# A change to a kernel

A Trainium2 kernel in raw Bass for eight cores. Each change is traced through the code before it is run; then its result is given, and at the end why.

## The inputs

From the reference program:

~~~python
D_MODEL = 1024
BATCH = 8
SEQ = 4096
DEPTH = 2
DEC_BATCH = 8
DEC_SEQ = 64
PAST_LEN = 1024
Q_BLOCK = 128
FOX_HEADS = 8
FOX_HEAD_DIM = 64
FOX_DIM = FOX_HEADS * FOX_HEAD_DIM
CONV_DIM = 512
CONV_WIDTH = 3
GMLP_CHUNK = 128
GMLP_GROUPS = 8
GMLP_DIM = D_MODEL
GMLP_GROUP_DIM = GMLP_DIM // GMLP_GROUPS
MEM_LEN = 256
MEM_HEADS = 4
MEM_HEAD_DIM = 128
MEM_DIM = MEM_HEADS * MEM_HEAD_DIM
D_FF = ((8 * D_MODEL + 3 * 256 - 1) // (3 * 256)) * 256
N_EVEN = (DEPTH + 1) // 2
N_ODD = DEPTH // 2
DEEPNORM_ALPHA = (2 * DEPTH) ** 0.25
DEEPNORM_BETA = (8 * DEPTH) ** -0.25
LN_EPS = 1e-5
EVEN_SPLITS = (FOX_DIM, 2 * FOX_DIM, 3 * FOX_DIM, 3 * FOX_DIM + FOX_HEADS,
               3 * FOX_DIM + FOX_HEADS + CONV_DIM, 3 * FOX_DIM + FOX_HEADS + 2 * CONV_DIM)
EVEN_IN_DIM = 3 * FOX_DIM + FOX_HEADS + 3 * CONV_DIM
def setup_inputs(seed: int = 0) -> dict:
    key = jax.random.key(seed)
    ks = iter(jax.random.split(key, 40))
    nrm = lambda shape, s=1.0: jax.random.normal(next(ks), shape, jnp.float32) * s
    d = D_MODEL
    return {
        'x_prompt': nrm((BATCH, SEQ, d)),
        'x_sample': nrm((DEC_BATCH, DEC_SEQ, d)),
        'cache_fox_k': nrm((N_EVEN, DEC_BATCH, PAST_LEN, FOX_HEADS, FOX_HEAD_DIM)),
        'cache_fox_v': nrm((N_EVEN, DEC_BATCH, PAST_LEN, FOX_HEADS, FOX_HEAD_DIM)),
        'cache_fox_logf': jax.nn.log_sigmoid(nrm((N_EVEN, DEC_BATCH, PAST_LEN, FOX_HEADS)) + 2.5),
        'state_conv': nrm((N_EVEN, DEC_BATCH, CONV_WIDTH - 1, CONV_DIM), 0.5),
        'cache_mem_k': nrm((DEPTH, DEC_BATCH, MEM_LEN, MEM_HEADS, MEM_HEAD_DIM)),
        'cache_mem_v': nrm((DEPTH, DEC_BATCH, MEM_LEN, MEM_HEADS, MEM_HEAD_DIM)),
        'mem_prompt': nrm((BATCH, MEM_LEN, d)),
        'w_in_even': nrm((N_EVEN, d, EVEN_IN_DIM), d ** -0.5),
        'b_forget': jax.random.uniform(next(ks), (N_EVEN, FOX_HEADS), jnp.float32, 1.0, 4.0),
        'conv_w': nrm((N_EVEN, CONV_WIDTH, CONV_DIM), CONV_WIDTH ** -0.5),
        'w_out_even': nrm((N_EVEN, FOX_DIM + CONV_DIM, d), (FOX_DIM + CONV_DIM) ** -0.5 * DEEPNORM_BETA),
        'w_in_odd': nrm((N_ODD, d, 2 * GMLP_DIM), d ** -0.5),
        'b_in_odd': nrm((N_ODD, 2 * GMLP_DIM), 0.02),
        'gmlp_norm_g': 1.0 + nrm((N_ODD, GMLP_DIM), 0.02),
        'gmlp_norm_b': nrm((N_ODD, GMLP_DIM), 0.02),
        'gmlp_w_s': nrm((N_ODD, GMLP_GROUPS, GMLP_CHUNK, GMLP_CHUNK), GMLP_CHUNK ** -0.5),
        'gmlp_b_s': 1.0 + nrm((N_ODD, GMLP_GROUPS, GMLP_CHUNK), 0.02),
        'w_out_odd': nrm((N_ODD, GMLP_DIM, d), GMLP_DIM ** -0.5 * DEEPNORM_BETA),
        'mem_w_q': nrm((DEPTH, d, MEM_DIM), d ** -0.5),
        'mem_w_k': nrm((DEPTH, d, MEM_DIM), d ** -0.5),
        'mem_w_v': nrm((DEPTH, d, MEM_DIM), d ** -0.5),
        'mem_w_o': nrm((DEPTH, MEM_DIM, d), MEM_DIM ** -0.5 * DEEPNORM_BETA),
        'ffn_w_gate': nrm((DEPTH, d, D_FF), d ** -0.5),
        'ffn_w_up': nrm((DEPTH, d, D_FF), d ** -0.5),
        'ffn_w_down': nrm((DEPTH, D_FF, d), D_FF ** -0.5 * DEEPNORM_BETA),
        'ln_g': 1.0 + nrm((DEPTH, 3, d), 0.02),
        'ln_b': nrm((DEPTH, 3, d), 0.02),
    }
~~~

## The kernel

This version passes the check below. Parts that the changes do not touch are left out, as marked.

~~~python
import contextlib
from dataclasses import dataclass
import numpy as np
import concourse.bass as bass
import concourse.mybir as mybir
from concourse.bass_utils import run_bass_kernel_spmd
F32 = mybir.dt.float32
BF16 = mybir.dt.bfloat16
AF = mybir.ActivationFunctionType
ALU = mybir.AluOpType
NTILE = 8
SMP = 8
# ... lines 13 to 27 left out
        self.at = {}
# ... lines 29 to 32 left out
        self.at[sem, key] = self.n[sem]
        return by
class Lane:
# ... lines 36 to 41 left out
    def wait_ge(self, sem, key):
        if not self.counts.known:
            return
        v = self.counts.known[sem, key]
        if v > self.seen.get(sem, 0):
            self.seen[sem] = v
            self.e.wait_ge(self.sems[sem], v)
    def done(self, key):
        return self.sems[self.name], self.counts.mark(self.name, key, 1)
# ... lines 51 to 53 left out
class Norm:
# ... lines 55 to 59 left out
    mu: object
    var: object
    rstd: object
# ... lines 63 to 72 left out
def fill_of(t):
# ... lines 74 to 76 left out
    out += [(('st', t, 0), 2, 3), (('ap', t, 0), 0, 0)]
    for h in range(4):
        out += [(('mq', t, h, 0), 4, 11 if h == 0 else 0), (('mq', t, h, 1), 4, 0)]
    for h in range(4):
        out += [(('sm', t, h), 2, 2 if h == 0 else 4), (('om', t, h), 4, 4)]
    for m in range(8):
        out.append((('mo', t, m), 4, 4 if m == 0 else 0))
    out += [(('st', t, 1), 2, 3), (('ap', t, 1), 0, 0), (('sp', t), 0, 0)]
    return out
def spread(pieces, n):
    n = n - 9
    gaps = sum(p[2] for p in pieces)
    work = sum(p[1] for p in pieces)
    gscale = min(1.0, 0.6 * n / max(gaps, 1))
    left = n - gaps * gscale
    at, pos = {}, 0.0
    for stage, w, g in pieces:
        pos += g * gscale
        at.setdefault(6 + min(int(pos), n - 1), []).append(stage)
        pos += w * left / work
    return at
def attention_order():
    steps = [(t, c, b) for t in range(NTILE) for c in range(4) for b in range(4 * t + 4)]
    out = [('bias', 0), ('aug', 0, 0), ('aug', 0, 1), ('aug', 0, 2), ('aug', 0, 3)]
    out += [('qt', 0, c) for c in range(4)] + [('cv', 0), ('x', 0)]
    places, n0 = {}, 0
    for g, (t, c, b) in enumerate(steps):
        if c == 0 and b == 0:
# ... lines 105 to 111 left out
            if t + 1 < NTILE:
                out.append(('cv', t + 1))
        if b == 0 and c == 1 and t + 1 < NTILE:
            out.append(('bias', t + 1))
# ... lines 116 to 119 left out
        out.append(('S', g))
        for stage in places.get(g - n0, ()):
            out.append(stage)
            if stage[0] == 'sp':
                out.append(('x', stage[1] + 1 if stage[1] < 6 else SMP if stage[1] == 6 else 7))
        if g >= 2:
            out.append(('PV', g - 2))
    out += [('PV', len(steps) - 2), ('PV', len(steps) - 1), ('free',)]
    out += [p[0] for p in fill_of(7)]
    return steps, out
STEPS, ATT = attention_order()
# ... lines 131 to 189 stand in the diff
def build_once(known):
    nc = bass.Bass("TRN2", target_bir_lowering=False)
    din = lambda name, shape: nc.dram_tensor(name, list(shape), F32, kind="ExternalInput").ap()
    dout = lambda name, shape: nc.dram_tensor(name, list(shape), F32, kind="ExternalOutput").ap()
# ... lines 194 to 214 left out
    with es:
# ... lines 216 to 281 left out
        norm2 = Norm((view(192000, (384,), F32), view(193536, (384,), F32)), view(195072, (384,), F32), view(196608, (384,), F32),
# ... lines 283 to 298 left out
        xbm = view(182272, (8, 512), BF16)
        norm3 = Norm((view(190464, (512,), F32), view(192512, (512,), F32)), view(194560, (512,), F32), view(196608, (512,), F32),
# ... lines 301 to 306 left out
        lng = lambda l, k, c: colsA[:, (l * 3 + k) * 8 + c:(l * 3 + k) * 8 + c + 1]
        lnb = lambda l, k, c: colsA[:, 48 + (l * 3 + k) * 8 + c:48 + (l * 3 + k) * 8 + c + 1]
# ... lines 309 to 313 left out
        wide = lambda a, k, n: a[:, 0:n].unsqueeze(1).to_broadcast([128, k, n])
# ... lines 315 to 322 left out
        def tensor_program(pe):
# ... lines 324 to 368 left out
            for i, t in enumerate(ORDER):
                tok0, n = cols_of(t)
                nsub = 1 if t == SMP else 4
                sw = 64 if t == SMP else 128
                nxt = [] if i + 1 == len(ORDER) else [0] if ORDER[i + 1] == SMP else [0, 1, 2, 3]
                xb = xba[i % 2]
# ... lines 375 to 452 left out
            for it in ATT:
# ... lines 454 to 484 left out
                elif kind == 'wo':
                    _, t, m, part = it
# ... lines 487 to 500 left out
                elif kind == 'st':
                    _, t, k = it
                    moments((t, 0, k), cols_of(t)[1], norm1, FILL)
                elif kind == 'mq':
                    _, t, h, part = it
# ... lines 506 to 513 left out
                elif kind == 'sm':
                    _, t, h = it
# ... lines 516 to 522 left out
                elif kind == 'om':
                    _, t, h = it
# ... lines 525 to 535 left out
                elif kind == 'mo':
                    _, t, m = it
# ... lines 538 to 556 left out
                elif kind == 'mem':
                    _, part, l = it
# ... lines 559 to 624 left out
            for it in GMLP:
# ... lines 626 to 631 left out
                nsub = 1 if t == SMP else 4
# ... lines 633 to 646 left out
                elif kind == 'mix':
                    g = it[2]
                    ps = rotate(six, ('mix', t, g), ('dve', ('tg', t, g)))
                    for s in range(nsub):
                        pe.wait_ge('dve', ('vn', t, s))
                        last = mm(ps[:, s * 128:s * 128 + sw], lhsT=VN[0:sw, s, g * 128:(g + 1) * 128], rhs=wsT[0:sw, g, 0:sw], start=True, stop=True)
                    last.then_inc(*pe.done(('mix', t, g)))
# ... lines 654 to 661 left out
                elif kind == 'st':
                    moments((t, 1, it[2]), n, norm3, (6, 7))
                elif kind == 'mq':
# ... lines 665 to 667 left out
                    for kc in range(8):
                        pe.wait_ge('act', ('xb', (t, 1, 0), kc))
                        last = mm(ps[:, 0:n], lhsT=mq1[:, kc, h * 128:(h + 1) * 128], rhs=xbm[:, kc, 0:n], start=(kc == 0), stop=(kc == 7))
                    last.then_inc(*pe.done(('qm1', t, h)))
                elif kind == 'sm':
# ... lines 673 to 679 left out
                elif kind == 'om':
# ... lines 681 to 691 left out
                elif kind == 'mo':
# ... lines 693 to 700 left out
        def scalar_program(act):
            bank = lambda key: PS[counts.bank[key]]
            run = act.e.activation
# ... lines 704 to 711 left out
            def square(ln, m, n, x, N, prior):
# ... lines 713 to 715 left out
                elif prior is not None:
                    act.wait_ge('pool', ('sum', prior))
                run(out=N.sq[m % 2][:, 0:n], in_=x[:, m, 0:n], func=AF.Square).then_inc(*act.done(('sq', ln, m)))
            def deviation(ln, n, N):
                act.wait_ge('dve', ('var', ln))
# ... lines 721 to 730 stand in the diff
                for s in subs:
                    for half in range(2):
                        act.wait_ge('pe', ('xin', t, s, half))
                        if i > 0:
                            act.wait_ge('x0s', ORDER[i - 1])
                            act.wait_ge('dve', ('xb', ORDER[i - 1], 0 if ORDER[i - 1] == SMP else 3))
# ... lines 737 to 744 left out
            for i, t in enumerate(ORDER):
                tok0, n = cols_of(t)
                nsub = 1 if t == SMP else 4
# ... lines 748 to 762 left out
                for p in ('kt', 'vt'):
                    for s in range(nsub):
                        stage((p, t, s), sw)
                evict_x(i + 1, nxt[2:4]) if nxt else None
                lt = lft[0:sw, 0:nsub, :]
                act.wait_ge('dve', ('f', t))
                run(out=lt, in_=lt, func=AF.Exp, scale=-1.0).then_inc(*act.done(('fe', t)))
                act.wait_ge('act', ('fe', t))
                run(out=lt, in_=lt, func=AF.Ln, bias=1.0).then_inc(*act.done(('fl', t)))
                for cc in range(4):
# ... lines 773 to 780 left out
                    run(out=ca[cc % 2][:, 0:n], in_=pre[cc % 2][:, 0:n], func=AF.Copy, scale=cwcol(0, cc)).then_inc(*act.done(('ca', t, cc)))
                if t == SMP:
# ... lines 783 to 786 left out
                    for h in range(8):
# ... lines 788 to 790 left out
                        run(out=sP[h % 2][:, 0:8, :], in_=sS[h % 2][:, 0:8, :], func=AF.Exp)
                        run(out=sP[h % 2][0:64, 8, :], in_=sS[h % 2][0:64, 8, :], func=AF.Exp).then_inc(*act.done(('sexp', h)))
# ... lines 793 to 796 left out
            def mem_out(key):
                j = outs[0]
                outs[0] += 1
                if j >= 4:
                    act.wait_ge(f'mo{j % 4}', j - 4)
                act.e.copy(out=mst_out[j % 4][:, :], in_=bank(key)[:, :]).then_inc(*act.done(key))
            for it in ATT:
                kind = it[0]
                if kind == 'S':
# ... lines 806 to 809 left out
                    act.wait_ge('dve', ('bias', t))
                    if g >= 4:
                        act.wait_ge('pe', ('pv', g - 4))
                    for e_ in range(2):
                        h = 2 * c + e_
                        run(out=Pb[g % 4][:, e_, qlo:512], in_=bank(('s', g, e_))[:, qlo:512], func=AF.Exp, bias=biasb[t % 2][:, b, h:h + 1],
                            scale=0.125).then_inc(*act.done(('exp', g, e_)))
                elif kind == 'st':
                    _, t, k = it
                    deviation((t, 0, k), cols_of(t)[1], norm1)
                elif kind == 'sm':
                    _, t, h = it
                    n = cols_of(t)[1]
                    for mb in range(2):
                        act.wait_ge('pe', ('sm', t, h, mb))
                        if h >= 2:
                            act.wait_ge('pe', ('om', t, h - 2))
                        run(out=PM[(h % 2) * 2 + mb][:, 0:n], in_=bank(('sm', t, h, mb))[:, 0:n], func=AF.Exp, scale=MSC).then_inc(*act.done(('pm', t, h, mb)))
# ... lines 828 to 835 left out
                elif kind == 'mem':
                    _, part, l = it
# ... lines 838 to 847 left out
            def feed_forward(l):
                ysn = [0]
                for it in FFN[l]:
# ... lines 851 to 854 left out
                    if kind == 'gu':
                        f = it[2]
                        act.wait_ge('pe', ('g', l, i, f))
                        if f >= 2:
                            act.wait_ge('dve', ('ht', l, i, f - 2))
# ... lines 860 to 869 stand in the diff
                        for half in range(2):
                            j = ysn[0]
                            ysn[0] += 1
                            act.wait_ge('pe', ('y', i, s, half))
# ... lines 874 to 882 left out
            prior = [None]
            def recip(t, h, n):
# ... lines 885 to 888 left out
                run(out=r, in_=bank(('dm1', t, h))[:, 0:n], func=AF.Ln).then_inc(*act.done(('dml', t, h)))
                act.wait_ge('act', ('dml', t, h))
                run(out=r, in_=r, func=AF.Exp, scale=-1.0).then_inc(*act.done(('rcm', t, h)))
            for it in GMLP:
                kind = it[0]
                if kind == 'free':
# ... lines 895 to 898 left out
                nsub = 1 if t == SMP else 4
                x = xTg[TAG[t] % 2]
                if kind == 'v':
# ... lines 902 to 908 stand in the diff
                    run(out=rs4[0:sw, 0:nsub], in_=rs4[0:sw, 0:nsub], func=AF.Exp, scale=-0.5).then_inc(*act.done(('vrs', t)))
                elif kind == 'u':
                    c = it[2]
                    act.wait_ge('pe', ('u', t, c))
                    run(out=UT[:, c, 0:n], in_=bank(('u', t, c))[:, 0:n], func=AF.Gelu, bias=bincol(c)).then_inc(*act.done(('u', t, c)))
                elif kind in ('wo', 'mo'):
                    ln = (t, 1, 0 if kind == 'wo' else 1)
# ... lines 916 to 931 stand in the diff
                    act.e.copy(out=QM1[:, h, 0:n], in_=bank(('qm1', t, h))[:, 0:n]).then_inc(*act.done(('qm1', t, h)))
                elif kind == 'sm':
                    h = it[2]
                    for mb in range(2):
# ... lines 936 to 938 left out
                        run(out=PM1[(h % 2) * 2 + mb][:, 0:n], in_=bank(('sm1', t, h, mb))[:, 0:n], func=AF.Exp, scale=MSC).then_inc(*act.done(('pm1', t, h, mb)))
                elif kind == 'om':
                    recip(t, it[2], n)
            feed_forward(1)
        def vector_program(dve):
            bank = lambda key: PS[counts.bank[key]]
            tt, ts, copy = dve.e.tensor_tensor, dve.e.tensor_scalar, dve.e.tensor_copy
            stt = dve.e.scalar_tensor_tensor
            def residual(ln, m, n, x):
                dve.wait_ge('pe', ('proj', ln, m))
                stt(out=x[:, m, 0:n], in0=x[:, m, 0:n], scalar=ALPHA, in1=bank(('proj', ln, m))[:, 0:n],
                    op0=ALU.mult, op1=ALU.add).then_inc(*dve.done(('res', ln, m)))
            def moments(ln, n, N):
                dve.wait_ge('pe', ('st', ln))
                copy(out=N.mu[:, 0:n], in_=bank(('mean', ln))[:, 0:n]).then_inc(*dve.done(('mu', ln)))
                dve.wait_ge('dve', ('mu', ln))
# ... lines 955 to 960 stand in the diff
                    tt(out=v, in0=v, in1=wide(N.mu, 4, n), op=ALU.subtract).then_inc(*dve.done(('sub', ln, h)))
                dve.wait_ge('act', ('rstd', ln))
                for h in range(2):
                    v = x[:, 4 * h:4 * h + 4, 0:n]
                    dve.wait_ge('dve', ('sub', ln, h))
                    tt(out=v, in0=v, in1=wide(N.rstd, 4, n), op=ALU.mult).then_inc(*dve.done(('nrm', ln, h)))
            def cast_x(i, subs):
                t = ORDER[i]
                sw = 64 if t == SMP else 128
                for s in subs:
                    dve.wait_ge('act', ('xin', t, s, 1))
                    copy(out=xba[i % 2][:, :, s * 128:s * 128 + sw], in_=xTa[:, :, s * 128:s * 128 + sw]).then_inc(*dve.done(('xb', t, s)))
            cast_x(0, (0, 1, 2, 3))
            for i, t in enumerate(ORDER):
                tok0, n = cols_of(t)
                nsub = 1 if t == SMP else 4
# ... lines 977 to 980 left out
                for s in range(nsub):
# ... lines 982 to 984 left out
                lt = lft[0:sw, 0:nsub, :]
# ... lines 986 to 988 left out
                tt(out=lt, in0=bank(('f', t))[0:sw, 0:8 * nsub].rearrange("p (a b) -> p a b", a=nsub), in1=bfb[0:sw, :].unsqueeze(1).to_broadcast([sw, nsub, 8]),
                   op=ALU.add).then_inc(*dve.done(('f', t)))
                dve.wait_ge('act', ('fl', t))
                ts(out=lnew, in0=lt, scalar1=-1.0, scalar2=None, op0=ALU.mult).then_inc(*dve.done(('lf', t)))
# ... lines 993 to 995 left out
                for cc in range(4):
# ... lines 997 to 1001 left out
                    tt(out=p[:, 2:2 + n], in0=bank(('cg', t, cc))[:, 0:n], in1=htmp[cc % 2][:, 0:n], op=ALU.mult).then_inc(*dve.done(('cg', t, cc)))
# ... lines 1003 to 1006 left out
                    stt(out=a, in0=p[:, 1:1 + n], scalar=cwcol(1, cc), in1=a, op0=ALU.mult, op1=ALU.add).then_inc(*dve.done(('c1', t, cc)))
                    dve.wait_ge('dve', ('c1', t, cc))
                    stt(out=a, in0=p[:, 2:2 + n], scalar=cwcol(2, cc), in1=a, op0=ALU.mult, op1=ALU.add).then_inc(*dve.done(('c2', t, cc)))
# ... lines 1010 to 1014 left out
                    tt(out=out, in0=bank(('bg', t, cc))[:, 0:n], in1=a, op=ALU.mult).then_inc(*dve.done(('bg', t, cc)))
                    dve.wait_ge('dve', ('bg', t, cc))
                    if cc == 0:
                        dve.wait_ge('pe', ('cum', t))
                        ps = bank(('cum', t))
                        if t == SMP:
                            for b in range(9):
# ... lines 1022 to 1024 left out
                                tt(out=carry_s[:, b + 1, :], in0=tot, in1=carry_s[:, b, :], op=ALU.add).then_inc(*dve.done(('carry', t, b)))
                            dve.wait_ge('dve', ('carry', t, 8))
                            tt(out=ctok_s[:, 0:8, :], in0=ps[:, 0:64].rearrange("p (a b) -> p a b", a=8), in1=carry_s[:, 0:8, :], op=ALU.add)
                            tt(out=ctok_s[0:64, 8, :], in0=ps[0:64, 128:136], in1=carry_s[0:64, 8, :], op=ALU.add).then_inc(*dve.done(('cum', t)))
                            dve.wait_ge('dve', ('cum', t))
                            tt(out=bias_s[:, 0:8, :], in0=wide(carry_s[:, 9, :], 8, 8), in1=ctok_s[:, 0:8, :], op=ALU.subtract)
                            tt(out=bias_s[0:64, 8, :], in0=carry_s[0:64, 9, :], in1=ctok_s[0:64, 8, :], op=ALU.subtract).then_inc(*dve.done('bias_s'))
                        else:
                            for j in range(4):
# ... lines 1034 to 1036 left out
                                tt(out=carry[:, b + 1, :], in0=ps[:, 32 + 8 * j:40 + 8 * j], in1=carry[:, b, :], op=ALU.add).then_inc(*dve.done(('carry', t, b)))
                            dve.wait_ge('dve', ('carry', t, 4 * t + 3))
                            tt(out=ctok[:, 4 * t:4 * t + 4, :], in0=four(ps[:, 0:32]), in1=carry[:, 4 * t:4 * t + 4, :], op=ALU.add).then_inc(*dve.done(('cum', t)))
# ... lines 1040 to 1078 left out
            for it in ATT:
# ... lines 1080 to 1091 left out
                elif kind == 'aug':
                    _, t, c = it
# ... lines 1094 to 1104 left out
                elif kind == 'PV':
# ... lines 1106 to 1109 left out
                    if b == 4 * t + 3:
# ... lines 1111 to 1116 left out
                        if oms:
                            dve.wait_ge('dve', ('om',) + oms[-1])
                        dve.e.reciprocal(out=Rc[:, :], in_=De[:, :]).then_inc(*dve.done(('rcp', t, c)))
                        cats.append((t, c))
                        dve.wait_ge('dve', ('rcp', t, c))
                        tt(out=cat[t % 2][:, c, :], in0=Nu[:, :], in1=Rc[:, :], op=ALU.mult).then_inc(*dve.done(('cat', t, c)))
                elif kind == 'wo' and it[3] == 1:
                    _, t, m, _ = it
                    dve.wait_ge('xt0', ('x', t))
                    residual((t, 0, 0), m, cols_of(t)[1], xTa)
                elif kind == 'mo':
                    _, t, m = it
                    if m == 0:
                        dve.wait_ge('dve', ('aff', (t, 0, 0), 7))
                        dve.wait_ge('pool', ('xb', (t, 0, 0), 1))
                    residual((t, 0, 1), m, cols_of(t)[1], xTa)
                elif kind == 'st':
                    _, t, k = it
                    moments((t, 0, k), cols_of(t)[1], norm1)
                elif kind == 'ap':
                    _, t, k = it
                    n = cols_of(t)[1]
                    ln = (t, 0, k)
                    normalize(ln, n, xTa, norm1)
                    for c in range(8):
                        dve.wait_ge('dve', ('nrm', ln, c // 4))
                        ts(out=xTa[:, c, 0:n], in0=xTa[:, c, 0:n], scalar1=lng(0, k, c), scalar2=lnb(0, k, c), op0=ALU.mult, op1=ALU.add).then_inc(*dve.done(('aff', ln, c)))
                elif kind == 'mq' and it[3] == 1:
                    _, t, h, _ = it
# ... lines 1146 to 1148 left out
                elif kind == 'om':
                    _, t, h = it
                    n = cols_of(t)[1]
                    dve.wait_ge('pe', ('om', t, h))
                    dve.wait_ge('mkd', 1)
                    dve.wait_ge('dve', ('cat',) + cats[-1])
                    if h > 0:
                        dve.wait_ge('dve', ('om', t, h - 1))
                    dve.e.reciprocal(out=Rc[:, 0:n], in_=bank(('dm', t, h))[:, 0:n]).then_inc(*dve.done(('rcm', t, h)))
                    dve.wait_ge('dve', ('rcm', t, h))
                    tt(out=OM[:, h, 0:n], in0=bank(('om', t, h))[:, 0:n], in1=Rc[:, 0:n], op=ALU.mult).then_inc(*dve.done(('om', t, h)))
                    oms.append((t, h))
# ... lines 1161 to 1166 left out
            def feed_forward(l):
                for it in FFN[l]:
# ... lines 1169 to 1172 left out
                    if kind == 'gu':
# ... lines 1174 to 1177 left out
                            dve.wait_ge('xs0', ('x1', 7))
                        tt(out=HT[:, f, 0:n], in0=bank(('u', l, i, f))[:, 0:n], in1=sg[f % 2][:, 0:n], op=ALU.mult).then_inc(*dve.done(('ht', l, i, f)))
                    elif kind == 'dn':
                        dve.wait_ge(f'xt{i % 2}', ('ffn', l, i))
# ... lines 1182 to 1189 stand in the diff
                dve.wait_ge('pe', ('rows', g // 4))
                stt(out=BS2[:, g, :], in0=bank(('rows', g // 4))[:, (g % 4) * 128:(g % 4 + 1) * 128], scalar=gnbcol(g), in1=BS2[:, g, :],
                    op0=ALU.mult, op1=ALU.add).then_inc(*dve.done(('bs2', g)))
            dve.wait_ge('bvb', 0)
            def v_moments(t, s, sw):
                for half in range(2):
                    dve.wait_ge('act', ('vg', t, s))
                    last = dve.e.bn_stats(out=bns[0:sw, s, half, :], in_=vst[s][0:sw, half * 512:(half + 1) * 512])
                last.then_inc(*dve.done(('bn', t, s)))
                dve.wait_ge('dve', ('bn', t, s))
                dve.e.bn_aggr(out=mvar[0:sw, s, :], in_=bns[0:sw, s, :, :]).then_inc(*dve.done(('vm', t, s)))
            for it in GMLP:
                kind = it[0]
                if kind == 'free':
# ... lines 1204 to 1207 left out
                nsub = 1 if t == SMP else 4
                x = xTg[TAG[t] % 2]
                if kind == 'v':
                    s = it[2]
                    if t == 1 and s == 0:
                        dve.wait_ge('gvo', 0)
                    for half in range(2):
                        dve.wait_ge('pe', ('v', t, s, half))
                        tt(out=vst[s][0:sw, half * 512:(half + 1) * 512], in0=bank(('v', t, s, half))[0:sw, :], in1=bvb[0:sw, half * 512:(half + 1) * 512],
# ... lines 1217 to 1224 stand in the diff
                        if t == SMP:
                            ts(out=v, in0=v, scalar1=mvar[0:sw, s, 0:1], scalar2=rs4[0:sw, s:s + 1], op0=ALU.subtract, op1=ALU.mult).then_inc(*dve.done('xh'))
                            dve.wait_ge('dve', 'xh')
                            copy(out=VN[0:sw, s, :], in_=v).then_inc(*dve.done(('vn', t, s)))
                            dve.wait_ge('gam', 1)
                            tt(out=v, in0=v, in1=gam[0:sw, :], op=ALU.mult).then_inc(*dve.done('xg'))
                            dve.wait_ge('dve', 'xg')
                            tt(out=v, in0=v, in1=bet[0:sw, :], op=ALU.add).then_inc(*dve.done('gvs'))
                        else:
                            ts(out=VN[0:sw, s, :], in0=v, scalar1=mvar[0:sw, s, 0:1], scalar2=rs4[0:sw, s:s + 1], op0=ALU.subtract, op1=ALU.mult).then_inc(*dve.done(('vn', t, s)))
                elif kind == 'mix':
                    g = it[2]
                    m4 = lambda a: a.rearrange("p (a b) -> p a b", a=nsub)
                    dve.wait_ge('pe', ('mix', t, g))
# ... lines 1239 to 1242 left out
                    stt(out=m4(tmp), in0=m4(bank(('mix', t, g))[:, 0:n]), scalar=gngcol(g), in1=wide(BS2[:, g, :], nsub, sw),
                        op0=ALU.mult, op1=ALU.add).then_inc(*dve.done(('tg', t, g)))
                    dve.wait_ge('dve', ('tg', t, g))
                    dve.wait_ge('act', ('u', t, g))
                    tt(out=GT[:, g, 0:n], in0=tmp, in1=UT[:, g, 0:n], op=ALU.mult).then_inc(*dve.done(('gt', t, g)))
                elif kind in ('wo', 'mo'):
                    ln = (t, 1, 0 if kind == 'wo' else 1)
                    if kind == 'wo':
                        dve.wait_ge(f'xt{TAG[t] % 2}', ('gmlp', t))
                    else:
                        dve.wait_ge('act', ('aff', (t, 1, 0), it[2]))
# ... lines 1254 to 1261 stand in the diff
                    dve.wait_ge('act', ('rcm', t, h))
                    tt(out=OM1[:, h, 0:n], in0=bank(('om1', t, h))[:, 0:n], in1=Rm[h % 2][:, 0:n], op=ALU.mult).then_inc(*dve.done(('om1', t, h)))
            feed_forward(1)
        def pool_program(pool):
            e = pool.e
            tt = e.tensor_tensor
# ... lines 1268 to 1270 left out
            def add_up(ln, m, n, x, N, own, prior):
                pool.wait_ge('dve', ('res', ln, m))
                sq = N.sq[1 if own else m % 2]
                if own:
                    if m >= 2:
                        pool.wait_ge('pool', ('qa', ln, m - 1))
                    elif prior is not None:
                        pool.wait_ge('pool', ('sum', prior))
                    tt(out=(N.qacc if m == 0 else sq)[:, 0:n], in0=x[:, m, 0:n], in1=x[:, m, 0:n], op=ALU.mult).then_inc(*pool.done(('sq', ln, m)))
                if m == 0:
                    return
                if m == 7 and prior is not None:
# ... lines 1283 to 1288 stand in the diff
                    pool.wait_ge('pool', ('qa', ln, m - 1))
                if own:
                    pool.wait_ge('pool', ('sq', ln, m))
                else:
                    pool.wait_ge('act', ('sq', ln, m))
                q0 = N.sq[0] if (m == 1 and not own) else N.qacc
                tt(out=(N.qbf if m == 7 else N.qacc)[:, 0:n], in0=q0[:, 0:n], in1=sq[:, 0:n], op=ALU.add).then_inc(*pool.done(('sum', ln) if m == 7 else ('qa', ln, m)))
# ... lines 1296 to 1331 left out
            prior = None
            for it in ATT:
# ... lines 1334 to 1338 left out
                elif kind == 'wo' and it[3] == 1:
                    _, t, m, _ = it
                    if t == 0 and m == 0:
                        pool.wait_ge('pe', ('mv', 1, 1))
                    add_up((t, 0, 0), m, cols_of(t)[1], xTa, norm1, True, prior)
                    prior = (t, 0, 0) if m == 7 else prior
                elif kind == 'mo':
                    _, t, m = it
                    add_up((t, 0, 1), m, cols_of(t)[1], xTa, norm1, True, prior)
                    prior = (t, 0, 1) if m == 7 else prior
                elif kind == 'ap' and it[2] == 0:
# ... lines 1350 to 1352 left out
                    for j in range(4):
                        pool.wait_ge(f'mo{j}', 4 + j)
                    for h in range(2):
                        pool.wait_ge('dve', ('aff', ln, 4 * h + 3))
                        e.tensor_copy(out=xbo[:, 4 * h:4 * h + 4, 0:n], in_=xTa[:, 4 * h:4 * h + 4, 0:n]).then_inc(*pool.done(('xb', ln, h)))
                elif kind == 'free':
# ... lines 1359 to 1370 left out
            prior = (10, 'f', 0)
            for it in GMLP:
# ... lines 1373 to 1377 left out
                elif kind in ('wo', 'mo'):
                    _, t, m = it
                    ln = (t, 1, 0 if kind == 'wo' else 1)
                    add_up(ln, m, cols_of(t)[1], xTg[TAG[t] % 2], norm3, False, prior)
                    prior = ln if m == 7 else prior
# ... lines 1383 to 1428 left out
        def feed_sums(pool, l, add_up, at_free):
            prior = None if l == 0 else (7, 1, 1)
            for it in FFN[l]:
                if it[0] == 'ld' and it[1] + 1 < len(FFN_TILES):
                    ffn_x(pool, l, it[1] + 1)
                elif it[0] == 'dn':
                    _, i, m = it
                    ln = (i, 'f', l)
                    add_up(ln, m, FFN_TILES[i][1], xTf[i % 2], norm2, False, prior)
                    prior = ln if m == 7 else prior
                elif it[0] == 'free' and at_free is not None:
                    at_free(pool)
        def sync_program(sp):
# ... lines 1442 to 1473 left out
            for i, t in enumerate(ORDER):
                tok0, n = cols_of(t)
                nsub = 1 if t == SMP else 4
# ... lines 1477 to 1512 left out
            for it in ATT:
                kind = it[0]
                if kind == 'qt':
                    _, t, c = it
# ... lines 1517 to 1530 left out
                elif kind == 'sp':
                    t = it[1]
                    c0, n = cols_of(t)
                    sp.wait_ge('dve', ('aff', (t, 0, 1), 7))
                    dma(out=XD[1][:, :, c0:c0 + n], in_=xTa[:, :, 0:n]).then_inc(*sp.landed('xs0', ('x1', t)))
                elif kind == 'mem' and it[1] in ('k', 'v'):
                    _, part, l = it
                    for mb in range(2):
                        sp.wait_ge('act', ('m' + part, l, mb))
                        dma(out=(mkp if part == 'k' else mvp)[l, mb * 128:(mb + 1) * 128, :], in_=mst_out[outs % 4]).then_inc(*sp.landed(f'mo{outs % 4}', outs))
# ... lines 1541 to 1547 left out
            def feed_forward(l):
                ysn = 0
                for it in FFN[l]:
# ... lines 1551 to 1553 left out
                    if kind == 'ld':
# ... lines 1555 to 1564 left out
                    elif kind == 'sp':
                        sp.wait_ge('act', ('aff', ln, 7))
# ... lines 1567 to 1581 left out
            dma(out=BS2[:].rearrange("p a b -> p (a b)"), in_=gbs[0:1, :].partition_broadcast(128)).then_inc(*sp.landed('bs2', 0))
            dma(out=bvb, in_=b_in_odd[8:16, :].rearrange("a b -> (a b)").rearrange("(o n) -> o n", o=1).partition_broadcast(128)).then_inc(*sp.landed('bvb', 0))
            dma(out=memKT1, in_=MKD).then_inc(*sp.landed('mk1', 1))
            dma(out=memV1, in_=MVD).then_inc(*sp.landed('mk1', 0))
            flat = lambda a: a.rearrange("a b -> (a b)").rearrange("(o n) -> o n", o=1).partition_broadcast(64)
            for it in GMLP:
                kind = it[0]
                if kind == 'ld':
                    t = it[1]
                    c0, n = cols_of(t)
                    i = TAG[t]
                    sp.wait_ge('xs0', ('x2', 10))
                    sp.wait_ge('xs1', ('x2', 9))
                    if i >= 2:
                        sp.wait_ge(f'xs{i % 2}', ('x3', ORDER[i - 2]))
                    dma(out=xTg[i % 2][:, :, 0:n], in_=XD[2][:, :, c0:c0 + n]).then_inc(*sp.landed(f'xt{i % 2}', ('gmlp', t)))
                    if t == SMP:
                        sp.wait_ge('pool', ('sum', (0, 1, 0)))
                        dma(out=gam[0:64, :], in_=flat(gng)).then_inc(*sp.landed('gam', 0))
                        dma(out=bet[0:64, :], in_=flat(gnb)).then_inc(*sp.landed('gam', 1))
                elif kind == 'vn' and it[1] == SMP:
                    sp.wait_ge('dve', 'gvs')
                    dma(out=gvs[:, :], in_=vst[0][0:64, :]).then_inc(*sp.landed('gvo', 0))
                elif kind == 'sp':
                    t = it[1]
                    c0, n = cols_of(t)
                    sp.wait_ge('act', ('aff', (t, 1, 1), 7))
                    dma(out=XD[3][:, :, c0:c0 + n], in_=xTg[TAG[t] % 2][:, :, 0:n]).then_inc(*sp.landed(f'xs{TAG[t] % 2}', ('x3', t)))
            feed_forward(1)
            for j in range(4):
                sp.wait_ge(f'so{j}', [k for k in STGSEQ if STGIDX[k] % 4 == j][-1])
                sp.wait_ge(f'mo{j}', 4 + j)
# ... lines 1614 to 1619 left out
        def _(e):
            tensor_program(Lane(e, 'pe', sems, counts))
        @block.scalar
        def _(e):
            scalar_program(Lane(e, 'act', sems, counts))
        @block.vector
        def _(e):
            vector_program(Lane(e, 'dve', sems, counts))
        @block.gpsimd
        def _(e):
            pool_program(Lane(e, 'pool', sems, counts))
        @block.sync
        def _(e):
            sync_program(Lane(e, 'sp', sems, counts))
    return nc, counts
def build_program():
    _, counted = build_once({})
    return build_once(counted.at)[0]
def make_in_maps(inp):
# ... lines 1639 to 1648 left out
    for l in range(2):
        shared[f'mq{l}'] = f(inp['mem_w_q'][l]); shared[f'mk{l}'] = f(inp['mem_w_k'][l])
        shared[f'mv{l}'] = f(inp['mem_w_v'][l]); shared[f'mo{l}'] = f(inp['mem_w_o'][l])
# ... lines 1652 to 1654 left out
    for b in range(8):
# ... lines 1656 to 1664 left out
        maps.append(m)
    return maps
_CACHE = {}
def kernel(**inputs):
    inp = {k: np.asarray(v) for k, v in inputs.items()}
# ... lines 1670 to 1674 left out
    R = res.results
    st = lambda name: np.stack([np.asarray(R[b][name], dtype=np.float32) for b in range(8)], axis=0)
# ... lines 1677 to 1691 left out
~~~

## The check

Each version is built for the chip and then run in the instruction-level simulator with its race detector on. The run must end, and the outputs must be finite and agree with the reference within bounds. A version can fail by a data race, a semaphore race, a deadlock, NaN or inf, wrong values, a read of memory that it has not written, or a refusal by the build. The simulator fills memory that was never written with NaN and refuses most reads of bytes that still belong to an earlier tile.

## Change 1, to the kernel above

~~~diff
--- before.py
+++ after.py
@@ -131,59 +131,87 @@
 def ffn_order(l):
     out = []
     n = len(FFN_TILES)
+    def norm_of(i):
+        at = {3: [('st', i)], 4: [('sub', i, 0)], 5: [('rs', i), ('sub', i, 1)], 6: [('mul', i, 0)], 7: [('mul', i, 1)]}
+        for c in range(8):
+            at.setdefault(7 + c, []).append(('aff', i, c))
+        if l == 0:
+            at[15] = [('sp', i)]
+        else:
+            for s in range(3):
+                at[16 + 2 * s] = [('y', i, s)]
+        return at
     for i in range(n):
         out.append(('ld', i))
+        at = norm_of(i - 1) if i > 0 else {}
         for f in range(22):
             out.append(('gu', i, f))
-            if i > 0 and f == 3:
-                out += [('st', i - 1), ('ap', i - 1)] + ([('sp', i - 1)] if l == 0 else [])
-            if i > 0 and l == 1 and f in (12, 14, 16):
-                out.append(('y', i - 1, (f - 12) // 2))
+            out += at.get(f, [])
         if i == n - 1:
             out.append(('free',))
         for m in range(8):
             out.append(('dn', i, m))
-    out += [('st', n - 1), ('ap', n - 1)] + ([('sp', n - 1)] if l == 0 else [('y', n - 1, s) for s in range(3)])
+    for f, stages in sorted(norm_of(n - 1).items()):
+        out += stages
     return out
 def gmlp_order():
     out = []
     last = len(ORDER)
+    q = None
     for i in range(last + 1):
         t = ORDER[i] if i < last else None
         p = ORDER[i - 1] if i > 0 else None
+        nsub = 0 if t is None else 1 if t == SMP else 4
+        if t is None:
+            out.append(('free', 1))
+        else:
+            out.append(('ld', t))
+        for s in range(4):
+            if s < nsub:
+                out.append(('v', t, s))
+            if q is not None:
+                if s < 2:
+                    out.append(('mul', q, 1, s))
+                out += [('aff', q, 1, 2 * s), ('aff', q, 1, 2 * s + 1)]
+        if q is not None:
+            out.append(('sp', q))
+        if p is not None:
+            out.append(('st', p, 0))
+        for c in range(8):
+            if t is not None:
+                out.append(('u', t, c))
+            if c == 0 and t is not None:
+                out.append(('vs', t))
+            if c == 1:
+                if p is not None:
+                    out += [('sub', p, 0, 0), ('rs', p, 0), ('sub', p, 0, 1)]
+                if t is not None:
+                    out.append(('vr', t))
+            if c == 3 and p is not None:
+                out.append(('mul', p, 0, 0))
+            if c == 4 and p is not None:
+                out.append(('mul', p, 0, 1))
+            if c >= 4 and p is not None:
+                out += [('xb', p, 2 * (c - 4)), ('xb', p, 2 * (c - 4) + 1)]
         if t is not None:
-            out.append(('ld', t))
-            nsub = 1 if t == SMP else 4
-            for s in range(nsub):
-                out.append(('v', t, s))
-            if p is not None:
-                out += [('st', p, 0), ('ap', p, 0)]
             out.append(('vn', t))
-            for c in range(8):
-                out.append(('u', t, c))
-        else:
-            out += [('free', 1), ('st', p, 0), ('ap', p, 0)]
         if i == last - 1:
             out.append(('free', 0))
+        mix = [] if t is None else [('mix', t, g) for g in range(8)]
         if p is not None:
-            for h in range(4):
-                out.append(('mq', p, h))
-            for h in range(4):
-                out.append(('sm', p, h))
-                if h > 0:
-                    out.append(('om', p, h - 1))
-            out.append(('om', p, 3))
-            for m in range(8):
-                out.append(('mo', p, m))
-        if t is not None:
-            for g in range(8):
-                out.append(('mix', t, g))
-            if p is not None:
-                out += [('st', p, 1), ('ap', p, 1), ('sp', p)]
-            for m in range(8):
+            out += [('mq', p, 0), ('mq', p, 1), ('sm', p, 0), ('mq', p, 2), ('sm', p, 1), ('mq', p, 3), ('om', p, 0), ('sm', p, 2)] + mix[0:2]
+            out += [('aff', p, 0, 0), ('aff', p, 0, 1), ('om', p, 1), ('sm', p, 3)] + mix[2:4] + [('aff', p, 0, 2), ('aff', p, 0, 3), ('om', p, 2)]
+            out += mix[4:6] + [('aff', p, 0, 4), ('aff', p, 0, 5), ('om', p, 3)] + mix[6:8] + [('aff', p, 0, 6), ('aff', p, 0, 7)]
+            out += [('mo', p, m) for m in range(8)]
+        else:
+            out += mix
+        q = p
+        for m in range(8):
+            if t is not None:
                 out.append(('wo', t, m))
-        else:
-            out += [('st', p, 1), ('ap', p, 1), ('sp', p)]
+            if q is not None and m >= 4:
+                out.append((('st', q, 1), ('sub', q, 1, 0), ('sub', q, 1, 1), ('rs', q, 1))[m - 4])
+    out += [('mul', q, 1, 0), ('mul', q, 1, 1)] + [('aff', q, 1, c) for c in range(8)] + [('sp', q)]
     return out
 GMLP = gmlp_order()
 FFN = [ffn_order(0), ffn_order(1)]
@@ -721,10 +749,9 @@
                 run(out=N.rstd[:, 0:n], in_=N.var[:, 0:n], func=AF.Ln, bias=EPS).then_inc(*act.done(('lnv', ln)))
                 act.wait_ge('act', ('lnv', ln))
                 run(out=N.rstd[:, 0:n], in_=N.rstd[:, 0:n], func=AF.Exp, scale=-0.5).then_inc(*act.done(('rstd', ln)))
-            def affine(ln, n, x, l, k):
-                for c in range(8):
-                    act.wait_ge('dve', ('nrm', ln, c // 4))
-                    run(out=x[:, c, 0:n], in_=x[:, c, 0:n], func=AF.Identity, bias=lnb(l, k, c), scale=lng(l, k, c)).then_inc(*act.done(('aff', ln, c)))
+            def affine(ln, n, x, l, k, c):
+                act.wait_ge('dve', ('nrm', ln, c // 4))
+                run(out=x[:, c, 0:n], in_=x[:, c, 0:n], func=AF.Identity, bias=lnb(l, k, c), scale=lng(l, k, c)).then_inc(*act.done(('aff', ln, c)))
             def evict_x(i, subs):
                 t = ORDER[i]
                 sw = 64 if t == SMP else 128
@@ -860,10 +887,10 @@
                         run(out=sg[f % 2][:, 0:n], in_=bank(('g', l, i, f))[:, 0:n], func=AF.Silu).then_inc(*act.done(('sg', l, i, f)))
                     elif kind == 'dn':
                         square(ln, it[2], n, x, norm2, (i - 1, 'f', l) if i > 0 else None)
-                    elif kind == 'st':
+                    elif kind == 'rs':
                         deviation(ln, n, norm2)
-                    elif kind == 'ap':
-                        affine(ln, n, x, l, 2)
+                    elif kind == 'aff':
+                        affine(ln, n, x, l, 2, it[2])
                     elif kind == 'y':
                         s = it[2]
                         sw = min(128, n - s * 128)
@@ -902,7 +929,7 @@
                     s = it[2]
                     act.wait_ge('dve', ('vb', t, s, 1))
                     run(out=vst[s][0:sw, :], in_=vst[s][0:sw, :], func=AF.Gelu).then_inc(*act.done(('vg', t, s)))
-                elif kind == 'vn':
+                elif kind == 'vr':
                     act.wait_ge('dve', ('vm', t, nsub - 1))
                     run(out=rs4[0:sw, 0:nsub], in_=mvar[0:sw, 0:nsub, 1], func=AF.Ln, bias=EPS).then_inc(*act.done(('vln', t)))
                     act.wait_ge('act', ('vln', t))
@@ -916,16 +943,18 @@
                     square(ln, it[2], n, x, norm3, prior[0])
                     if it[2] == 7:
                         prior[0] = ln
-                elif kind == 'st':
+                elif kind == 'rs':
                     deviation((t, 1, it[2]), n, norm3)
-                elif kind == 'ap':
-                    k = it[2]
-                    ln = (t, 1, k)
+                elif kind == 'xb':
+                    c = it[2]
+                    ln = (t, 1, 0)
+                    act.wait_ge('dve', ('nrm', ln, c // 4))
+                    run(out=xbm[:, c, 0:n], in_=x[:, c, 0:n], func=AF.Identity, bias=lnb(1, 0, c), scale=lng(1, 0, c)).then_inc(*act.done(('xb', ln, c)))
+                elif kind == 'aff':
+                    _, _, k, c = it
                     if k == 0:
-                        for c in range(8):
-                            act.wait_ge('dve', ('nrm', ln, c // 4))
-                            run(out=xbm[:, c, 0:n], in_=x[:, c, 0:n], func=AF.Identity, bias=lnb(1, k, c), scale=lng(1, k, c)).then_inc(*act.done(('xb', ln, c)))
-                    affine(ln, n, x, 1, k)
+                        act.wait_ge('act', ('xb', (t, 1, 0), c))
+                    affine((t, 1, k), n, x, 1, k, c)
                 elif kind == 'mq':
                     h = it[2]
                     act.wait_ge('pe', ('qm1', t, h))
@@ -955,6 +984,14 @@
                 tt(out=N.var[:, 0:n], in0=N.mu[:, 0:n], in1=N.mu[:, 0:n], op=ALU.mult).then_inc(*dve.done(('mm', ln)))
                 dve.wait_ge('dve', ('mm', ln))
                 tt(out=N.var[:, 0:n], in0=bank(('msq', ln))[:, 0:n], in1=N.var[:, 0:n], op=ALU.subtract).then_inc(*dve.done(('var', ln)))
+            def center(ln, n, x, N, h):
+                v = x[:, 4 * h:4 * h + 4, 0:n]
+                tt(out=v, in0=v, in1=wide(N.mu, 4, n), op=ALU.subtract).then_inc(*dve.done(('sub', ln, h)))
+            def scale_up(ln, n, x, N, h):
+                v = x[:, 4 * h:4 * h + 4, 0:n]
+                dve.wait_ge('act', ('rstd', ln))
+                dve.wait_ge('dve', ('sub', ln, h))
+                tt(out=v, in0=v, in1=wide(N.rstd, 4, n), op=ALU.mult).then_inc(*dve.done(('nrm', ln, h)))
             def normalize(ln, n, x, N):
                 for h in range(2):
                     v = x[:, 4 * h:4 * h + 4, 0:n]
@@ -1182,8 +1219,10 @@
                         residual(ln, it[2], n, x)
                     elif kind == 'st':
                         moments(ln, n, norm2)
-                    elif kind == 'ap':
-                        normalize(ln, n, x, norm2)
+                    elif kind == 'sub':
+                        center(ln, n, x, norm2, it[2])
+                    elif kind == 'mul':
+                        scale_up(ln, n, x, norm2, it[2])
             feed_forward(0)
             dve.wait_ge('bs2', 0)
             for g in range(8):
@@ -1217,8 +1256,9 @@
                            op=ALU.add).then_inc(*dve.done(('vb', t, s, half)))
                     if s > 0:
                         v_moments(t, s - 1, sw)
+                elif kind == 'vs':
+                    v_moments(t, nsub - 1, sw)
                 elif kind == 'vn':
-                    v_moments(t, nsub - 1, sw)
                     dve.wait_ge('act', ('vrs', t))
                     for s in range(nsub):
                         v = vst[s][0:sw, :]
@@ -1254,8 +1294,10 @@
                     residual(ln, it[2], n, x)
                 elif kind == 'st':
                     moments((t, 1, it[2]), n, norm3)
-                elif kind == 'ap':
-                    normalize((t, 1, it[2]), n, x, norm3)
+                elif kind == 'sub':
+                    center((t, 1, it[2]), n, x, norm3, it[3])
+                elif kind == 'mul':
+                    scale_up((t, 1, it[2]), n, x, norm3, it[3])
                 elif kind == 'om':
                     h = it[2]
                     dve.wait_ge('pe', ('om1', t, h))
@@ -1283,6 +1325,8 @@
                     pool.wait_ge('pe', ('st', prior))
                 if m > 1:
                     pool.wait_ge('pool', ('sa', ln, m - 1))
+                elif prior is not None:
+                    pool.wait_ge('pool', ('sum', prior))
                 tt(out=(N.sbf if m == 7 else N.sacc)[:, 0:n], in0=(x[:, 0, 0:n] if m == 1 else N.sacc[:, 0:n]), in1=x[:, m, 0:n],
                    op=ALU.add).then_inc(*pool.done(('sa', ln, m)))
                 if m > 1:
~~~

### Trace

1. The hunks, in order.
 - `ffn_order`: `st`/`ap` split into `st`, `sub`, `rs`, `mul`, `aff`, placed at f = 3 to 14. `sp` moves to f = 15, `y` to 16/18/20.
 - `gmlp_order`: rebuilt. The second norm of a tile now straddles two iterations through `q`; `vn` is split into `vs`, `vr`, `vn`; `mix` is interleaved with attention. It touches norm3, `xTg[0..1]`, `xbm`, `rs4`, the six PSUM banks, and semaphores `xs0/1` and `xt0/1`.
 - Scalar `affine`: one column per call.
 - Scalar FFN: `rs` and `aff`.
 - Scalar GMLP: `vn` becomes `vr`.
 - Scalar GMLP: `rs`, `xb`, `aff`; `aff` with k = 0 waits on `xb`.
 - Vector: new `center` and `scale_up`.
 - Vector FFN: `sub` and `mul`.
 - Vector GMLP: `vs`, then `vn`.
 - Vector GMLP: `sub` and `mul`.
 - Pool `add_up`: an added wait on `('sum', prior)` for m = 1.
 The sync program is not changed.

2. FFN order. Does any stage run ahead of its producer? For tile i-1, trip i:
 - Vector runs `moments` at f = 3, `center` half 0 at f = 4, half 1 at f = 5, and `scale_up` at f = 6 and 7.
 - Scalar runs `deviation` at f = 5, which has `act.wait_ge('dve', ('var', ln))`. `var` is posted at f = 3 on Vector, whose own stage there needs only PE's `st`.
 - `scale_up` has `dve.wait_ge('act', ('rstd', ln))` and `('sub', ln, h)`.
 - `aff` c runs at f = 7 + c and waits on `('nrm', ln, c // 4)`. At c = 0 that is posted by Vector at f = 6, and at c = 7 (f = 14) by Vector at f = 7.
 No cycle appears. `center` reads `N.mu` after `moments` waited on its own `mu` mark. Closed.

3. FFN load against store. Does the later `sp` trap a load? Before, `sp` of i-1 stood after `ld` i, at f == 3; now it stands at f = 15, still between `ld` i and `ld` i+1. Relative to the loads the order on sync's queue is the same. Sync's FFN `ld` body is left out. The last tile's tail is emitted by ascending f, so `sp` at key 15 follows `aff` c = 7 at key 14. With l = 1, `y` comes last. Closed on the printed lines.

4. Pool's added wait. `pool.wait_ge('pool', ('sum', prior))` at m = 1 names the previous norm's sum, which the same engine issued at that norm's m = 7. It is an earlier instruction on the same lane, so it can only finish. Closed.

5. Scalar and Vector `v` chain in GMLP, trip with nsub = 4. `v` s calls `v_moments(t, s - 1)` for s = 1, 2, 3. `vs` after `u` 0 calls s = 3, and `vr` after `u` 1 waits `('vm', t, 3)`. Vector's `vn`, after all eight `u` stages, waits `('vrs', t)`. Scalar posts it at `vr`, having only `u` 0 and 1 and the previous tile's `rs` in front. `rs` for (p, 0) waits `var`, posted by Vector at `st` (p, 0), before the `u` stages. No cycle among these. For SMP, nsub = 1: `vs` calls s = 0, also right.

6. `xb` and `aff` for k = 0. `xb` c reads `x[:, c]` and writes `xbm`; `aff` overwrites the same column in place and first waits `('xb', (t, 1, 0), c)`. Both are on Scalar, in that order. `mo` on Vector waits `('aff', (t, 1, 0), it[2])`; all eight `aff` are emitted before the first `mo`. Closed.

7. Where does `q` stand at each loop top? `q = None` initially; `q = p` is executed near the end of each trip, before the `wo` loop.
 - i = 0: p is None, so q stays None.
 - i = 1: at the top q is None; then p = ORDER[0] and q = ORDER[0]. The `wo` loop emits `st`, `sub`, `sub`, `rs` for (ORDER[0], 1). No `mul`, `aff` or `sp` of ORDER[0] at k = 1 has been emitted yet.
 - i = 2: the top emits `('ld', ORDER[2])`, then `v` s with `mul`/`aff` of q = ORDER[0] at k = 1, and only then `('sp', ORDER[0])`.
 The old order put `('st', p, 1), ('ap', p, 1), ('sp', p)` inside trip i = 1, ahead of `ld` of trip 2. Now it falls behind.

8. Does sync's load depend on that store? In sync's GMLP loop `ld` does `i = TAG[t]`, then
 `if i >= 2: sp.wait_ge(f'xs{i % 2}', ('x3', ORDER[i - 2]))`,
 then the DMA into `xTg[i % 2]`. TAG's definition is left out, but its use as an index into ORDER here, and as the buffer parity, makes it the position. For t = ORDER[2], i = 2, the wait is on `xs0` with key `('x3', ORDER[0])`. The only line that marks that key is `.landed(f'xs{TAG[t] % 2}', ('x3', t))` in sync's own `sp` branch, for `('sp', ORDER[0])`. In the new GMLP list this entry comes after `('ld', ORDER[2])`, and sync runs the list in order.

9. Could the wait be satisfied or skipped? `Lane.wait_ge` skips only if `v` is not above `seen`. The value is the count after the `x3` store of ORDER[0]; earlier `xs0` waits on sync are for stores before it, such as `('x2', 10)`, so `v` exceeds `seen` and is emitted. The first build pass skips waits (`if not self.counts.known: return`), so it records the key even though it is marked later in program order; the second build finds a number and does not object. At run time `xs0` stays one DMA increment short, because the missing DMA sits behind the wait on the same sequencer. The Trainium skill's DMA page places a semaphore wait on the issuing sequencer before dispatch, so a later DMA of that queue cannot pass it.

10. Consequence. Sync stalls at the third GMLP load. Vector's `wo` for ORDER[2] waits `xt0` `('gmlp', ORDER[2])` and never proceeds, and sync never reaches `feed_forward(1)`. The hang does not depend on timing: every schedule has it. The same inversion would recur at i = 3 and after.

11. Other places briefly. norm3's `mu`, `var` and `rstd` have a single owner at a time: `mul` of (q, 1) precedes `st` of (p, 0) on Vector, and `rs` follows on Scalar. The six PSUM banks' `rotate` takes its release key in left-out lines for several kinds; nothing printed contradicts the new order.

12. Forecast. The FFN changes order their new accesses by printed waits, and no earlier fault was found. The certain fault is sync waiting at `ld` ORDER[2] for a store that it issues itself later, at `sp` ORDER[0]. That is met on every schedule once the second layer begins, so a deadlock is forecast.

Verdict before the run: it deadlocks (chance of passing: 3 in 100).

### Result

The version deadlocked.

~~~text
DeadlockException: Deadlock detected!
simulate(): machine quiescent with 5 timeline(s) still parked — deadlock:
  Core 0: SP waits for an instruction of its own.
  Core 0: SP is stuck at I-43105 (EventSemaphore, just before kernel.py:1641): s_xs0 (Sem130) is 240 and must be >= 256. SP I-43108 (DMACopy, kernel.py:1653) would add 16, but comes 3 instructions after this wait, on the same engine; 4 more instructions would add to it.
  Core 0: PL is stuck at I-41500 (EventSemaphore, just before kernel.py:1330): s_dve (Sem102) is 1749 and must be >= 1750. DVE I-37876 (TensorScalarPtr, kernel.py:978) would add 1, but comes 2 instructions after I-37874, where DVE is stuck; 867 more instructions would add to it.
  Core 0: PE is stuck at I-18372 (EventSemaphore, just before kernel.py:688): s_dve (Sem102) is 1749 and must be >= 1750. DVE I-37876 (TensorScalarPtr, kernel.py:978) would add 1, but comes 2 instructions after I-37874, where DVE is stuck; 867 more instructions would add to it.
  Core 0: ACT is stuck at I-31746 (EventSemaphore, just before kernel.py:746): s_dve (Sem102) is 1749 and must be >= 1750. DVE I-37876 (TensorScalarPtr, kernel.py:978) would add 1, but comes 2 instructions after I-37874, where DVE is stuck; 867 more instructions would add to it.
  Core 0: DVE is stuck at I-37874 (EventSemaphore, just before kernel.py:978): s_xt0 (Sem128) is 256 and must be >= 272. SP I-43106 (DMACopy, kernel.py:1641) would add 16, but comes 1 instruction after I-43105, where SP is stuck; 9 more instructions would add to it.
~~~

## Trying a fix

Steps 7 to 9 found it: SP waits at I-43105 for `s_xs0` to reach 256, while it holds 240, and SP's own I-43108 would add the 16. The list must give sync `('sp', q)` before `('ld', t)`; moving the load keeps the split norm.

~~~diff
--- before.py
+++ after.py
@@ -165,6 +165,4 @@
         if t is None:
             out.append(('free', 1))
-        else:
-            out.append(('ld', t))
         for s in range(4):
             if s < nsub:
@@ -176,4 +174,6 @@
         if q is not None:
             out.append(('sp', q))
+        if t is not None:
+            out.append(('ld', t))
         if p is not None:
             out.append(('st', p, 0))
~~~

From the third tile on, the store of `ORDER[i - 2]` now precedes the load that waits for it, and DVE had already reached the residual for that tile, so the stages in front need no such load. Moving `ld` also moves any left-out handler of it, likely harmless since only `v`, `mul`, `aff` and `sp` are crossed. The later trips, the `free` stages and the second feed-forward remain unproven, and could hide a race. Chance of passing: 76 in 100.

The patched version passed the check.

The run confirms that, for sync, storing `ORDER[i - 2]` before the load that waits for it cures the deadlock, and no fault hidden behind it showed up; the patched version was not run on a chip. On sync only `sp` and `ld` change places, so no extra order is added there, and the split norm stays. That moving `ld` is harmless on the other lanes rested on left-out handlers; the pass bears it out in this check.

## Why change 1 failed

The deciding rule comes from the code and the message: an engine cannot pass its own wait to reach the increment that meets it. Before the change, each trip after the first emitted `('st', p, 1), ('ap', p, 1), ('sp', p)` ahead of the next trip's `ld`, so sync had issued the store before it waited for it. A chip would hang too, by the rule of the Trainium skill's DMA page that step 9 uses.

The trace in hindsight. The forecast before the run was right, and steps 7 to 9 decided it. Step 10's chain from sync to Vector through `xt0` is confirmed.

Step 10's "The same inversion would recur at i = 3 and after" holds for the loads that remain: `last = len(ORDER)` and `ld` is emitted only for i < last, so it would recur for i = 3 to last - 1. In the failing run none of these is reached.

Step 8 took TAG to be the position in ORDER, its definition being left out; `xs0` and `xt0` in the message agree. Step 5 is false in "having only `u` 0 and 1 and the previous tile's `rs` in front": the trip's `v` stages and the `aff` stages of `q` also stand before `vr` on Scalar. The patched version keeps them there and passes, so the step's conclusion is not harmed. Step 11 leaves the PSUM release keys open; the patched version leaves the order of the PSUM stages as it was, and it passed.

To carry over. When a reordered work list moves an increment behind a wait on one engine, as here a store behind a load, check whether that wait counts the increment. Carry the loop variables as far as the first reuse of a buffer, here the third trip.
